# A change to a kernel

A Trainium2 kernel in raw Bass for eight cores. Each change is traced through the code before it is run; then its result is given, and at the end why.

## The inputs

From the reference program:

~~~python
D_MODEL = 2048
BATCH = 8
SEQ = 2048
DEPTH = 1
D_MIX = D_MODEL
HEAD_DIM = 64
D_ATTN = D_MIX // 2
N_Q_HEADS = D_ATTN // HEAD_DIM
N_KV_HEADS = 4
Q_PER_KV = N_Q_HEADS // N_KV_HEADS
D_KV = N_KV_HEADS * HEAD_DIM
WINDOW = 128
BLOCK = 128
ROPE_THETA = 10000.0
D_SSM = D_MIX - D_ATTN
SSM_GROUP = 16
N_SSM_GROUPS = D_SSM // SSM_GROUP
SSM_STATE = 64
D_IN = D_ATTN + 2 * D_KV + D_SSM
D_FF = ((8 * D_MODEL // 3 + 255) // 256) * 256
RMS_EPS = 1e-6
kernel_name = 'hymba_swa_sink_s5_sandwich_block'
def setup_inputs(seed: int = 0) -> dict:
    key = jax.random.key(seed)
    ks = jax.random.split(key, 24)
    f32 = jnp.float32
    def nrm(k, shape, scale):
        return jax.random.normal(k, shape, f32) * scale
    def gain(k, width):
        return 1.0 + nrm(k, (DEPTH, width), 0.05)
    G, N, P = N_SSM_GROUPS, SSM_STATE, SSM_GROUP
    x = nrm(ks[0], (BATCH, SEQ, D_MODEL), 1.0)
    positions = jnp.tile(jnp.arange(SEQ, dtype=jnp.int32)[None, :], (BATCH, 1))
    return {
        'x': x,
        'positions': positions,
        'g_pre_mix': gain(ks[1], D_MODEL),
        'w_in': nrm(ks[2], (DEPTH, D_MODEL, D_IN), D_MODEL ** -0.5),
        'sinks': nrm(ks[3], (DEPTH, N_Q_HEADS), 1.0),
        'a_re': -0.5 + nrm(ks[4], (DEPTH, G, N), 0.01),
        'a_im': math.pi * jnp.arange(N, dtype=f32)[None, None, :] + nrm(ks[5], (DEPTH, G, N), 0.01),
        'log_dt': jax.random.uniform(ks[6], (DEPTH, G), f32, math.log(1e-3), math.log(1e-1)),
        'b_re': nrm(ks[7], (DEPTH, G, N, P), (2 * P) ** -0.5),
        'b_im': nrm(ks[8], (DEPTH, G, N, P), (2 * P) ** -0.5),
        'c_re': nrm(ks[9], (DEPTH, G, P, N), (2 * N) ** -0.5),
        'c_im': nrm(ks[10], (DEPTH, G, P, N), (2 * N) ** -0.5),
        'd_skip': nrm(ks[11], (DEPTH, G, P), 1.0),
        'w_glu': nrm(ks[12], (DEPTH, D_SSM, D_SSM), D_SSM ** -0.5),
        'b_glu': nrm(ks[13], (DEPTH, D_SSM), 0.01),
        'g_attn_out': gain(ks[14], D_ATTN),
        'g_ssm_out': gain(ks[15], D_SSM),
        'w_o': nrm(ks[16], (DEPTH, D_MIX, D_MODEL), D_MIX ** -0.5),
        'g_post_mix': gain(ks[17], D_MODEL),
        'g_pre_ffn': gain(ks[18], D_MODEL),
        'w_gate': nrm(ks[19], (DEPTH, D_MODEL, D_FF), D_MODEL ** -0.5),
        'w_up': nrm(ks[20], (DEPTH, D_MODEL, D_FF), D_MODEL ** -0.5),
        'w_down': nrm(ks[21], (DEPTH, D_FF, D_MODEL), D_FF ** -0.5),
        'g_post_ffn': gain(ks[22], D_MODEL),
    }
~~~

## The kernel

This version passes the check below. Parts that the changes do not touch are left out, as marked.

~~~python
import sys
import math
import heapq
import numpy as np
from contextlib import ExitStack
import concourse.bass as bass
import concourse.mybir as mybir
from concourse.bass_utils import run_bass_kernel_spmd
F32 = mybir.dt.float32
BF16 = mybir.dt.bfloat16
I32 = mybir.dt.int32
AF = mybir.ActivationFunctionType
ALU = mybir.AluOpType
AX = mybir.AxisListType
BASE = 17408
GRAN = 32
ESZ = {F32: 4, BF16: 2, I32: 4}
N_SP_SEMS = 44
N_SW_SEMS = 24
TABLE_US = 1.4
SET_OF = {AF.Exp: (6, 0), AF.Ln: (6,), AF.Sin: (18,), AF.Silu: (18,), AF.Gelu_apprx_tanh: (11,), AF.Tanh: (0, 11, 18)}
SET_NAME = {0: "exp_and_others", 6: "natural_log_exp_and_others", 18: "silu_and_others", 11: "gelu_apprx_tanh_and_others"}
# ... lines 23 to 25 left out
    def __init__(self):
        self.deps = {}
        self.rdeps = []
        self.dma = False
        self.sem = None
        self.val = 0
        self.prev = None
        self.signal = False
        self.aset = None
        self.nb = 0
        self.load = None
class Eng:
    def __init__(self, P, name):
        self.P = P
        self.name = name
    def __getattr__(self, method):
        P, name = self.P, self.name
        def call(*args, **kw):
            return P.record(name, method, args, kw)
        return call
def _free(ap):
    n = 1
    for s, c in ap.ap[1:]:
        n *= c
    return n
def ap_bytes(ap):
    n = 1
    for s, c in ap.ap:
        n *= c
    return n * ESZ[ap.dtype]
class Prog:
# ... lines 57 to 63 left out
        self.prio = 0.0
        self.exp0 = False
        self.tag = ""
        self.V = Eng(self, "vector")
        self.A = Eng(self, "scalar")
        self.G = Eng(self, "gpsimd")
        self.T = Eng(self, "tensor")
# ... lines 71 to 112 left out
        op.prio = self.prio
# ... lines 114 to 125 left out
    def group(self):
        P = self
        class G:
            def __enter__(s):
                P.cur = P.begin("tensor")
                return P.cur
            def __exit__(s, *a):
                P.cur = None
        return G()
    def _dep(self, op, d, raw):
        if d is op:
            return
        if d.eng == op.eng and not d.dma:
            if op.eng == "tensor" or (not raw and not op.dma and not STRICT):
                op.deps.setdefault(d.idx, 0)
                return
        op.deps[d.idx] = 1
# ... lines 143 to 211 left out
    def record(self, eng, method, args, kw):
# ... lines 213 to 224 left out
        return op
    def dma(self, out, in_, q="sync", rk=(), wk=(), cast=False, **kw):
        op = self.begin(q)
        op.dma = True
        kw = dict(kw, out=out, in_=in_)
        op.calls.append(("dma_start", (), kw))
        self.track(op, (), kw, "dma")
        self.touch(op, [("d", k) for k in rk], 0xFF, False)
        self.touch(op, [("d", k) for k in wk], 0xFF, True)
        nb = max(ap_bytes(out), ap_bytes(in_))
        tr = kw.get("transpose")
        op.dur = (1.5 if tr else 0.6) if q == "sync" else 1.0
        op.nb = nb / (200.0 if tr else 250.0) / 1000.0
        return op
    def pick(self, st):
        return st[0]
# ... lines 241 to 330 left out
    def emit(self):
# ... lines 332 to 380 left out
        with ExitStack() as st:
            sems = {e: st.enter_context(nc.semaphore("es_" + e)) for e in self.order}
            for pl in pools.values():
                for s in pl:
                    sems[s] = st.enter_context(nc.semaphore("d_%s%d" % s))
# ... lines 386 to 412 left out
PE_SLACK = 0.6
SLACK = 0.2
SWITCH_PRIO = 400.0
STRICT = True
D = 2048
L = 2048
NT = 16
DFF = 5632
NFC = 44
EPS = 1e-6
INV2PI = 1.0 / (2.0 * math.pi)
TWO_PI = 2.0 * math.pi * (1.0 - 2e-7)
MAGIC = 12582912.0
KB = 1024
C_INVF = 0
C_SINK = 32
C_GSSM = 48
C_BGLU = 56
C_ARA = 64
C_AIA = 96
C_LDA = 128
C_KT = 160
C_DSK = 177
NSM = 241
GPRIO = 405.0
APR = 10.0
ADV = 0.0
LOOK = 2
def build_nc():
    nc = bass.Bass("TRN2", target_bir_lowering=False)
    def din(name, shape, dt=F32):
        return nc.dram_tensor(name, list(shape), dt, kind="ExternalInput").ap()
    def dscr(name, shape, dt):
        return nc.dram_tensor(name, list(shape), dt, kind="Internal").ap()
# ... lines 447 to 451 left out
    gvecs = din("gvecs", [5, D])
# ... lines 453 to 460 left out
    out = nc.dram_tensor("out", [L, D], F32, kind="ExternalOutput").ap()
    hscr = dscr("hscr", [L, D], F32)
    ffscr = dscr("ffscr", [1024, D], F32)
# ... lines 464 to 466 left out
    def sb(nm, off, shape, dt):
        cnt[0] += 1
        return nc.alloc_sbuf_tensor_at("%s.%d" % (nm, cnt[0]), list(shape), dt, offset=BASE + off)
    def cap(t, off, dims):
        return bass.AP(tensor=t, offset=off, ap=[list(d) for d in dims])
    P = Prog(nc)
    V, A, G, T = P.V, P.A, P.G, P.T
    with ExitStack() as st:
        ps = st.enter_context(nc.psum_tensor("ps", [128, 8, 512], F32))
        psb = ps[:, :, :].bitcast(BF16)
        XN = 0
        QO = 64 * KB
        KVO = 96 * KB
        WSO = 114 * KB
        SO = 146 * KB
        CO = 198 * KB
# ... lines 483 to 507 left out
        def col(n=1):
            c = scol[0]
            scol[0] = (c + 8) % 64
            return stat[:, c:c + n, 0]
# ... lines 512 to 515 left out
        P.prio = -1000.0
# ... lines 517 to 519 left out
        xs = [sb("xs", SO + 24 * KB + 4 * KB * i, [128, 2048], BF16) for i in range(2)]
        w_in_v = w_in.rearrange("(c p) n -> p c n", p=128)
        def load_w(slot, c0, rk=(), wk=()):
            for i in range(2):
                P.dma(ws[slot][:, 8 * i:8 * i + 8, :], w_in_v[:, 8 * i:8 * i + 8, c0:c0 + 512], q="gpsimd", rk=rk,
                      wk=[(k, i) for k in wk])
# ... lines 526 to 530 left out
        load_w(0, 1536, wk=("wu",))
        V.tensor_copy(out=identb[:, :], in_=idf[:, :])
        V.tensor_scalar(out=negib[:, :], in0=idf[:, :], scalar1=-1.0, scalar2=None, op0=ALU.mult)
# ... lines 534 to 537 left out
        V.tensor_reduce(out=ngs[:, :], in_=sm[:, C_SINK:C_SINK + 16].rearrange("p (a b) -> p a b", a=4), axis=AX.X,
                        op=ALU.max, negate=True)
        V.tensor_scalar(out=hb[:, :], in0=sm[:, C_BGLU:C_BGLU + 8], scalar1=0.5, scalar2=None, op0=ALU.mult)
        def rstd(r, ms, k=0):
            A.activation(out=r, in_=ms, func=AF.Ln, bias=epsb[:, k:k + 1])
            A.activation(out=r, in_=r, func=AF.Exp, scale=-0.5)
        def frac(dst, src, tmp):
            V.tensor_scalar(out=tmp, in0=src, scalar1=MAGIC, scalar2=MAGIC, op0=ALU.add, op1=ALU.subtract)
            V.tensor_tensor(out=dst, in0=src, in1=tmp, op=ALU.subtract)
# ... lines 547 to 566 left out
        P.prio = -500.0
        for tt in range(NT):
            xnorm(tt)
        load_w(1, 2048)
        P.prio = 50.0
# ... lines 572 to 574 left out
        V.tensor_copy(out=posf[:, :], in_=posi[:, :])
        V.tensor_tensor(out=rt0[:, :, :], in0=cap(posf, 0, [[16, 128], [1, 16], [0, 32]]),
                        in1=cap(sm, C_INVF, [[NSM, 128], [0, 16], [1, 32]]), op=ALU.mult)
        V.tensor_scalar(out=rt0[:, :, :], in0=rt0[:, :, :], scalar1=INV2PI, scalar2=None, op0=ALU.mult)
        frac(rt2[:, :, :], rt0[:, :, :], rt1[:, :, :])
        A.activation(out=rt0[:, :, :], in_=rt2[:, :, :], func=AF.Abs)
        A.activation(out=snT[:, :, 1, :], in_=rt2[:, :, :], func=AF.Sin, scale=TWO_PI)
        A.activation(out=snT[:, :, 0, :], in_=rt2[:, :, :], func=AF.Sin, scale=-TWO_PI)
        A.activation(out=cosT[:, :, :], in_=rt0[:, :, :], func=AF.Sin, scale=-TWO_PI, bias=pih[:, :])
        P.prio = -100.0
        PR = QO
# ... lines 586 to 590 left out
        LP = sb("LP", PR + 14336, [128, 2, 544], F32)
        TT_ = [sb("TT", PR + 18688 + 2304 * i, [128, 576], F32) for i in range(4)]
        Kst = sb("Kst", PR + 27904, [128, 8, 128], BF16)
        sv = [sb("sv", PR + 29952 + 128 * i, [128, 32], F32) for i in range(12)]
        RO = SO + 32 * KB
# ... lines 596 to 602 left out
        ARA, AIA, LDA = (sm[:, c:c + 32] for c in (C_ARA, C_AIA, C_LDA))
        dtA, marg, thp, nr, den, f1, f2, fre, fim, den2, f3, f4 = [s[:, :] for s in sv[:12]]
        dt_t, marg_t, thp_t, fre_t, fim_t = sv[0], sv[1], sv[2], sv[7], sv[8]
        A.activation(out=dtA, in_=LDA, func=AF.Exp)
        V.tensor_tensor(out=marg, in0=ARA, in1=dtA, op=ALU.mult)
        V.scalar_tensor_tensor(out=thp, in0=AIA, scalar=INV2PI, in1=dtA, op0=ALU.mult, op1=ALU.mult)
        t0, t1, t2, t3 = [cap(t, 0, [[576, 128], [32, 17], [1, 32]]) for t in TT_]
        kbc = cap(sm, C_KT, [[NSM, 128], [1, 17], [0, 32]])
        V.tensor_tensor(out=t0, in0=cap(marg_t, 0, [[32, 128], [0, 17], [1, 32]]), in1=kbc, op=ALU.mult)
        A.activation(out=t0, in_=t0, func=AF.Exp)
        V.tensor_tensor(out=t1, in0=cap(thp_t, 0, [[32, 128], [0, 17], [1, 32]]), in1=kbc, op=ALU.mult)
        frac(t1, t1, t2)
        V.tensor_copy(out=f8[:, :], in_=TT_[1][:, 512:544])
        V.tensor_copy(out=rho8[:, :], in_=TT_[0][:, 512:544])
        A.activation(out=t2, in_=t1, func=AF.Abs)
        A.activation(out=t3, in_=t1, func=AF.Sin, scale=TWO_PI)
        A.activation(out=t2, in_=t2, func=AF.Sin, scale=-TWO_PI, bias=pih[:, :])
        LPr = LP[:, 0, :].rearrange("p (k q) -> p k q", q=32)
        LPi = LP[:, 1, :].rearrange("p (k q) -> p k q", q=32)
        V.tensor_tensor(out=LPr, in0=t0, in1=t2, op=ALU.mult)
        V.tensor_tensor(out=LPi, in0=t0, in1=t3, op=ALU.mult)
        lre, lim = LP[:, 0, 288:320], LP[:, 1, 288:320]
        V.tensor_scalar(out=nr, in0=lre, scalar1=-1.0, scalar2=None, op0=ALU.add)
        V.tensor_tensor(out=den, in0=ARA, in1=ARA, op=ALU.mult)
        V.tensor_tensor(out=den2, in0=AIA, in1=AIA, op=ALU.mult)
        V.tensor_tensor(out=den, in0=den, in1=den2, op=ALU.add)
        V.reciprocal(out=den, in_=den)
        V.tensor_tensor(out=f1, in0=nr, in1=ARA, op=ALU.mult)
        V.tensor_tensor(out=f2, in0=lim, in1=AIA, op=ALU.mult)
        V.tensor_tensor(out=f1, in0=f1, in1=f2, op=ALU.add)
        V.tensor_tensor(out=fre, in0=f1, in1=den, op=ALU.mult)
        V.tensor_tensor(out=f3, in0=lim, in1=ARA, op=ALU.mult)
        V.tensor_tensor(out=f4, in0=nr, in1=AIA, op=ALU.mult)
        V.tensor_tensor(out=f3, in0=f3, in1=f4, op=ALU.subtract)
        V.tensor_tensor(out=fim, in0=f3, in1=den, op=ALU.mult)
        def v16(ap_):
            return ap_.rearrange("p (q n) -> p q n", n=16)
# ... lines 640 to 643 left out
        V.tensor_tensor(out=u0, in0=Br, in1=frb, op=ALU.mult)
        V.tensor_tensor(out=u1, in0=Bi, in1=fib, op=ALU.mult)
        V.tensor_tensor(out=v16(Bb[:, 0, :]), in0=u0, in1=u1, op=ALU.subtract)
        V.tensor_tensor(out=u0, in0=Bi, in1=frb, op=ALU.mult)
        V.tensor_tensor(out=u1, in0=Br, in1=fib, op=ALU.mult)
        V.tensor_tensor(out=v16(Bb[:, 1, :]), in0=u0, in1=u1, op=ALU.add)
        A.activation(out=Bh[:, :, :], in_=Bb[:, :, :], func=AF.Copy)
        A.activation(out=Cf[:, 1, :], in_=Cf[:, 1, :], func=AF.Copy, scale=-1.0)
        def prep(b):
            q0 = 4 * b
            def lk(ri, k0, nk):
                return cap(LP, 544 * ri + 32 * k0 + q0, [[1088, 128], [1, 4], [32, nk], [0, 16]])
            def bc(t, ri, nk):
                return cap(t, 512 * ri + 16 * q0, [[1024, 128], [16, 4], [0, nk], [1, 16]])
            def o(t, nk):
                return cap(t, 0, [[576, 128], [16 * nk, 4], [16, nk], [1, 16]])
            def oA(ri):
                return cap(A1s[b % 2], 128 * ri, [[1024, 128], [256, 4], [16, 8], [1, 16]])
            def oC(ri):
                return cap(CLs[b % 3], 144 * ri, [[1152, 128], [288, 4], [16, 9], [1, 16]])
# ... lines 664 to 692 left out
        def bank3():
            bk = pj[0] % 3
            pj[0] += 1
            return bk
        def proj_u(h):
            sl = ws[h % 2]
            for tb in range(4):
                for blk in range(4):
                    bk = bank3()
                    with P.group():
                        for c in range(16):
                            T.matmul(ps[:, bk, :], lhsT=sl[:, c, blk * 128:(blk + 1) * 128],
                                     rhs=xnT[:, c, tb * 512:(tb + 1) * 512], start=(c == 0), stop=(c == 15))
                    A.activation(out=ust[:, blk, :, tb * 64:(tb + 1) * 64],
                                 in_=ps[:, bk, :].rearrange("p (c j) -> p j c", j=8), func=AF.Copy)
            for blk in range(4):
                c0 = (4 * h + blk) * 128
                P.dma(uscr[:, c0:c0 + 128, :].rearrange("j p c -> p j c"), ust[:, blk, :, :], wk=[("u", 4 * h + blk)])
        RK = WSO + 16 * KB
        rbuf = []
        for o_ in (RK, RK + 3072):
# ... lines 714 to 718 left out
        nh_ = [0]
        def load_h(segs, rk=()):
            w = wh[nh_[0] % 2]
            nh_[0] += 1
            o_ = 0
            for c0, n in segs:
                P.dma(w[:, :, o_:o_ + n], w_in_v[:, :, c0:c0 + n], q="gpsimd", rk=rk)
                o_ += n
            return w
        def rope(bk, tt):
            rr, rA, rB = rbuf[tt % 2]
            A.activation(out=rr[:, :], in_=ps[:, bk, 0:256], func=AF.Copy)
            V.tensor_tensor(out=rA[:, :], in0=rr[:, :], in1=cap(cosT, tt * 32, [[512, 128], [0, 8], [1, 32]]), op=ALU.mult)
            rv = rB[:, :].rearrange("p (h t d) -> p h t d", t=2, d=32)
            pv = rr[:, :].rearrange("p (h t d) -> p h t d", t=2, d=32)
            for t_ in range(2):
                G.tensor_tensor(out=rv[:, :, t_, :], in0=pv[:, :, 1 - t_, :],
                                in1=cap(snT, tt * 64 + 32 * t_, [[1024, 128], [0, 4], [1, 32]]), op=ALU.mult)
        def proj_h(kind, w, i0=0):
            for tt in range(NT):
# ... lines 739 to 753 left out
                else:
                    E_ = G if i0 < 4 else V
# ... lines 756 to 768 left out
        def ssm_tab(q):
            y, k = ytmp[q % 2], ktmp[q % 2]
            tf, tb_ = tabF[q % 2], tabB[q % 2]
            A.activation(out=y[:, :], in_=ctab[:, :], func=AF.Copy, scale=f8[:, q:q + 1])
            G.tensor_scalar(out=k[:, :], in0=y[:, :], scalar1=MAGIC, scalar2=MAGIC, op0=ALU.add, op1=ALU.subtract)
            G.tensor_tensor(out=y[:, :], in0=y[:, :], in1=k[:, :], op=ALU.subtract)
            A.activation(out=k[:, :], in_=y[:, :], func=AF.Abs)
            A.activation(out=tf[:, 1, :], in_=y[:, :], func=AF.Sin, scale=TWO_PI)
            A.activation(out=tf[:, 0, :], in_=k[:, :], func=AF.Sin, scale=-TWO_PI, bias=pih[:, :])
            A.activation(out=tb_[:, 1, :], in_=y[:, :], func=AF.Sin, scale=TWO_PI)
            A.activation(out=tb_[:, 2, :], in_=y[:, :], func=AF.Sin, scale=-TWO_PI)
            A.activation(out=tb_[:, 0, :], in_=k[:, :], func=AF.Sin, scale=-TWO_PI, bias=pih[:, :])
        def ssm_pair(q):
# ... lines 782 to 787 left out
            AT, CL, KT, U = A1Ts[b8 % 3], CLs[b8 % 3], KTs[b8 % 3], uring[b8 % 2]
            tf, tb_ = tabF[q % 2], tabB[q % 2]
            pa, pb = pab[q % 2]
            R = Rb
# ... lines 792 to 833 left out
        zraw = [sb("zraw", SO + 32 * KB + 4096 * i, [128, 8, 256], BF16) for i in range(2)]
        zT = [sb("zT", SO + 16 * KB * (1 - h), [128, 8, 1024], BF16) for h in range(2)]
        wglu = [sb("wglu", o_, [128, 4, 1024], BF16) for o_ in (WSO, WSO + 24 * KB)]
        sgb = sb("sgb", SO + 48 * KB, [128, 512], F32)
        sqb = [sb("sqb", SO + 50 * KB + 1024 * i, [128, 512], BF16) for i in range(2)]
        def zconv():
            for b in range(8):
                zr = zraw[b % 2]
                P.dma(zr[:, :, :], zscr[:, b * 128:(b + 1) * 128, :].rearrange("j p c -> p j c"),
                      rk=[("z", b, j) for j in range(8)], wk=[("zr", b)])
                for h in range(2):
                    bk = 4 + 2 * h
                    with P.group():
                        for k in range(4):
                            T.matmul(ps[:, bk + k // 2, (k % 2) * 256:(k % 2) * 256 + 256], lhsT=identb[:, :],
                                     rhs=zr[:, 2 * k:2 * k + 2, h * 128:(h + 1) * 128], start=True, stop=True)
                    A.activation(out=zT[h][:, b, :].rearrange("p (c j) -> p c j", j=8),
                                 in_=ps[:, bk:bk + 2, :].rearrange("p a (j c) -> p c (a j)", c=128), func=AF.Gelu_apprx_tanh)
        def glu():
            n = 0
            for tb in range(4):
                zt = zT[tb // 2]
                zs = slice((tb % 2) * 512, (tb % 2) * 512 + 512)
                ts_ = slice(tb * 512, (tb + 1) * 512)
                for e8 in range(8):
                    bk = (0, 1, 4)[n % 3]
                    sg, sq = (sgb[:, :], ps[:, bk, :])[n % 2], sqb[n % 2]
                    n += 1
                    with P.group():
                        for c in range(8):
                            T.matmul(ps[:, bk, :], lhsT=wglu[c // 4][:, c % 4, e8 * 128:(e8 + 1) * 128], rhs=zt[:, c, zs],
                                     start=(c == 0), stop=(c == 7))
                    A.activation(out=sg, in_=ps[:, bk, :], func=AF.Tanh, scale=0.5, bias=hb[:, e8:e8 + 1])
                    V.scalar_tensor_tensor(out=M1[:, e8, ts_], in0=sg, scalar=1.0, in1=zt[:, e8, zs], op0=ALU.add,
                                           op1=ALU.mult)
                    if e8 % 4 == 0:
                        G.tensor_tensor(out=sq[:, :], in0=M1[:, e8, ts_], in1=M1[:, e8, ts_], op=ALU.mult)
                    else:
                        A.activation(out=sq[:, :], in_=M1[:, e8, ts_], func=AF.Square)
                    with P.group():
                        T.matmul(ps[:, 5, :], lhsT=onesb[:, :], rhs=sq[:, :], start=(e8 == 0), stop=(e8 == 7))
                rstd(rbc[:, :], ps[:, 5, :], 1)
# ... lines 876 to 878 left out
        AO = SO + 32 * KB
        Pb = [sb("Pb", o_, [128, 4, 2, 128], BF16) for o_ in (AO, AO + 2048, AO + 14 * KB)]
        PT = [sb("PT", AO + 4096 + 2048 * i, [128, 8, 128], BF16) for i in range(2)]
        attn = sb("attn", AO + 8192, [128, 1024], F32)
        anb = sb("anb", AO + 12288, [128, 1024], BF16)
        def attention(tt):
            tsl = slice(tt * 128, (tt + 1) * 128)
            s_ = ast[tt % 2]
            for a in range(2):
                for b in range(2):
                    j = 2 * a + b
                    rows = slice(64 * b, 64 * b + 64)
                    pb_, pt_ = Pb[(4 * tt + j) % 3], PT[j % 2]
                    sb0 = 2 + 2 * (j % 2) if tt >= LOOK else 2
                    with P.group():
                        for i in range(4):
                            T.matmul(ps[:, sb0 + i // 2, (i % 2) * 256:(i % 2) * 256 + 256], lhsT=qT[rows, 4 * a + i, tsl],
                                     rhs=kT[rows, a, tt * 128:tt * 128 + 256], start=True, stop=True)
                    sc = ps[:, sb0:sb0 + 2, :]
                    mx, nm = s_[:, j:j + 1], s_[:, 4 + j:5 + j]
                    V.tensor_reduce(out=mx, in_=sc, axis=AX.XY, op=ALU.max, negate=True)
                    V.tensor_scalar(out=nm, in0=mx, scalar1=0.125, scalar2=ngs[:, j:j + 1], op0=ALU.mult, op1=ALU.min)
                    A.activation(out=pb_[:, :, :, :].rearrange("p (a b) k q -> p a (b k q)", a=2), in_=sc, func=AF.Exp, bias=nm,
                                 scale=0.125)
                    G.affine_select(out=pb_[:, :, 0, :], in_=pb_[:, :, 0, :], pattern=[[0, 4], [1, 128]],
                                    compare_op=ALU.is_gt, fill=0.0, base=0, channel_multiplier=-1)
                    G.affine_select(out=pb_[:, :, 1, :], in_=pb_[:, :, 1, :], pattern=[[0, 4], [-1, 128]],
                                    compare_op=ALU.is_ge, fill=0.0, base=0, channel_multiplier=1)
                    P.dma(pt_[:, :, :], pb_[:, :, :, :].rearrange("p a b c -> p (a b c)"), transpose=True)
                    with P.group():
                        for i in range(4):
                            for kb in range(2):
# ... lines 911 to 914 left out
                V.tensor_tensor(out=sev, in0=sm[:, C_SINK + 8 * a:C_SINK + 8 * a + 8].rearrange("p (j i) -> p j i", j=2),
                                in1=cap(s_, 4 + 2 * a, [[48, 128], [1, 2], [0, 4]]), op=ALU.add)
                A.activation(out=se, in_=se, func=AF.Exp)
                po = ps[:, 6:8, 0:260].rearrange("p b (i d) -> p b i d", d=65)
                dn = s_[:, 24 + 8 * a:32 + 8 * a]
                V.tensor_tensor(out=dn.rearrange("p (j i) -> p j i", j=2), in0=po[:, :, :, 64], in1=sev, op=ALU.add)
                V.reciprocal(out=dn, in_=dn)
                V.tensor_tensor(out=attn[:, a * 512:(a + 1) * 512].rearrange("p (b i d) -> p b i d", b=2, d=64),
                                in0=po[:, :, :, 0:64], in1=cap(s_, 24 + 8 * a, [[48, 128], [4, 2], [1, 4], [0, 64]]), op=ALU.mult)
            ms, r = col(), col()
            A.activation(out=anb[:, :], in_=attn[:, :], func=AF.Square, scale=1.0 / 32.0, accum_out=ms)
            rstd(r, ms)
            A.activation(out=attn[:, :], in_=attn[:, :], func=AF.Copy, scale=r)
            G.tensor_tensor(out=anb[:, :], in0=attn[:, :], in1=gat[:, :], op=ALU.mult)
            P.dma(qT[:, :, tsl], anb[:, :], transpose=True)
        Wo = [sb("Wo", o_, [128, 2, 2048], BF16) for o_ in (0, 8 * KB, 16 * KB, 24 * KB, WSO + 8 * KB, WSO + 16 * KB, SO + 16 * KB,
                                                            SO + 24 * KB)]
        xr = sb("xr", SO, [128, 2048], F32)
        Ab = sb("Ab", SO + 8 * KB, [128, 2048], F32)
        gpm = sb("gpm", WSO, [128, 2048], F32)
        gpf = sb("gpf", WSO + 24 * KB, [128, 2048], F32)
        hn = sb("hn", SO + 48 * KB, [128, 2048], BF16)
        hnT = sb("hnT", 32 * KB, [128, 16, 2048], BF16)
        w_o_v = w_o.rearrange("(c p) n -> p c n", p=128)
        def load_wo(k):
            for i in range(2):
                P.dma(Wo[k][:, :, i * 1024:(i + 1) * 1024], w_o_v[:, 2 * k:2 * k + 2, i * 1024:(i + 1) * 1024], q="gpsimd",
                      rk=[("zr", b) for b in range(8)])
        junk = [sb("junk", CO + 4096 + 1024 * i, [128, 512], BF16) for i in range(2)]
        def oproj(tt):
            tsl = slice(tt * 128, (tt + 1) * 128)
            P.dma(xr[:, :], x[tt * 128:(tt + 1) * 128, :])
            ss = col(4)
            for cb in range(4):
                cs = slice(cb * 512, (cb + 1) * 512)
                for h in range(2):
                    with P.group():
                        for c in range(8 * h, 8 * h + 8):
                            l_ = qT[:, c, tsl] if c < 8 else M1[:, c - 8, tsl]
                            T.matmul(ps[:, cb % 2, :], lhsT=l_, rhs=Wo[c // 2][:, c % 2, cs], start=(c == 0), stop=(c == 15))
                A.activation(out=junk[cb % 2][:, :], in_=ps[:, cb % 2, :], func=AF.Square, scale=1.0 / math.sqrt(D),
                             accum_out=ss[:, cb:cb + 1])
                V.tensor_tensor(out=Ab[:, cs], in0=ps[:, cb % 2, :], in1=gpm[:, cs], op=ALU.mult)
            ms, r = col(), col()
            V.tensor_reduce(out=ms, in_=ss, axis=AX.X, op=ALU.add)
            rstd(r, ms)
            V.scalar_tensor_tensor(out=xr[:, :], in0=Ab[:, :], scalar=r, in1=xr[:, :], op0=ALU.mult, op1=ALU.add)
            P.dma(hscr[tsl, :], xr[:, :], wk=[("h", tt)])
            m2, r2 = col(), col()
            A.activation(out=hn[:, :], in_=xr[:, :], func=AF.Square, scale=1.0 / math.sqrt(D), accum_out=m2)
            rstd(r2, m2)
            V.scalar_tensor_tensor(out=hn[:, :], in0=xr[:, :], scalar=r2, in1=gpf[:, :], op0=ALU.mult, op1=ALU.mult)
            P.dma(hnT[:, :, tsl], hn[:, :], transpose=True)
        WA = [KVO, SO + 32 * KB]
        wgt = [sb("wgt", o_, [128, 16, 256], BF16) for o_ in WA]
        wup = [sb("wup", o_ + 8 * KB, [128, 16, 256], BF16) for o_ in WA]
        wdn = [sb("wdn", WA[i // 4] + 4 * KB * (i % 4), [128, 4, 512], BF16) for i in range(8)]
        gpo = sb("gpo", 16 * KB, [128, 2048], F32)
        ev = [sb("ev", 24 * KB + 2048 * i, [128, 512], F32) for i in range(4)]
        ho = [112 * KB, CO, CO + 2 * KB] + [114 * KB + 2 * KB * i for i in range(32)] + [2 * KB * i for i in range(8)] + [SO + 48 * KB]
        hid = [sb("hid", o_, [128, 1024], BF16) for o_ in ho]
        hf = sb("hf", 32 * KB, [128, 16, 1024], F32)
        hf2 = sb("hf2", 32 * KB, [128, 8, 2048], F32)
        hring = [sb("hring", o_, [128, 2048], F32) for o_ in [24 * KB] + [WSO + 8 * KB * i for i in range(4)] + [WA[0]]]
        wg_v = w_gate.rearrange("(c p) n -> p c n", p=128)
        wu_v = w_up.rearrange("(c p) n -> p c n", p=128)
        wd_v = w_down.rearrange("(f p) n -> p f n", p=128)
        nd = [0]
        ne = [0]
        fss = sb("fss", c1 + 1536, [128, 16, 4], F32)
        def gate_up(blk):
            for s in range(22):
                wg, wu = wgt[(s + blk) % 2], wup[(s + blk) % 2]
                P.dma(wg[:, :, :], wg_v[:, :, s * 256:(s + 1) * 256], q="gpsimd")
                P.dma(wu[:, :, :], wu_v[:, :, s * 256:(s + 1) * 256], q="gpsimd", wk=[("gu", blk, s)])
                for f in range(2):
                    fc = 2 * s + f
                    b0 = 4 * (fc % 2)
                    for k, w in ((0, wg), (2, wu)):
                        for tb in range(2):
                            t0_ = blk * 1024 + tb * 512
                            with P.group():
                                for c in range(16):
                                    T.matmul(ps[:, b0 + k + tb, :], lhsT=w[:, c, f * 128:(f + 1) * 128],
                                             rhs=hnT[:, c, t0_:t0_ + 512], start=(c == 0), stop=(c == 15))
                    for tb in range(2):
                        sg = ev[ne[0] % 4]
                        ne[0] += 1
                        A.activation(out=sg[:, :], in_=ps[:, b0 + tb, :], func=AF.Silu)
                        V.tensor_tensor(out=hid[fc][:, tb * 512:(tb + 1) * 512], in0=sg[:, :], in1=ps[:, b0 + 2 + tb, :],
                                        op=ALU.mult)
        def load_dn(f, cs):
            w = wdn[nd[0] % 8]
            nd[0] += 1
            P.dma(w[:, :, :], wd_v[:, 4 * f:4 * f + 4, cs], q="gpsimd")
            return w
        def down(blk):
            for db in range(4):
                cs = slice(db * 512, (db + 1) * 512)
                last = 5 if blk == 1 and db == 3 else 9
                for fq in range(last + 1):
                    chunk = [load_dn(f, cs) for f in (range(last, 11) if fq == last else (fq,))]
                    for t in range(8):
                        with P.group():
                            for k, w in enumerate(chunk):
                                for f4 in range(4):
                                    fc = 4 * (fq + k) + f4
                                    T.matmul(ps[:, t, :], lhsT=hid[fc][:, t * 128:(t + 1) * 128], rhs=w[:, f4, :],
                                             start=(fc == 0), stop=(fc == NFC - 1))
                        if fq != last:
                            continue
                        tt = 8 * blk + t
                        if blk == 0:
                            e_ = ev[ne[0] % 4]
                            ne[0] += 1
                            V.tensor_tensor(out=e_[:, :], in0=ps[:, t, :], in1=gpo[:, cs], op=ALU.mult)
                            P.dma(ffscr[t * 128:(t + 1) * 128, cs], e_[:, :], wk=[("f", t, db)])
                            A.activation(out=ps[:, t, :], in_=ps[:, t, :], func=AF.Square, scale=1.0 / math.sqrt(D),
                                         accum_out=fss[:, tt, db:db + 1])
                            continue
                        A.activation(out=junk[t % 2][:, :], in_=ps[:, t, :], func=AF.Square, scale=1.0 / math.sqrt(D),
                                     accum_out=fss[:, tt, db:db + 1])
                        V.tensor_tensor(out=hf2[:, t, cs], in0=ps[:, t, :], in1=gpo[:, cs], op=ALU.mult)
                        if db == 3:
                            epi1(t)
        def rs_of(tt):
            ms, r = col(), col()
            V.tensor_reduce(out=ms, in_=fss[:, tt, :], axis=AX.X, op=ALU.add)
            rstd(r, ms)
            return r
        def epi0(t):
            k = t % 2
            fb, hb2 = hf[:, 4 * k:4 * k + 4, 0:512], hf[:, 8 + 4 * k:12 + 4 * k, 0:512]
            rows = slice(t * 128, (t + 1) * 128)
            P.dma(fb, ffscr[rows, :].rearrange("p (a n) -> p a n", a=4), rk=[("f", t, db) for db in range(4)] + [("gu", 1, 3 + 2 * t)])
            P.dma(hb2, hscr[rows, :].rearrange("p (a n) -> p a n", a=4), rk=[("h", t)])
            r = rs_of(t)
            V.scalar_tensor_tensor(out=fb, in0=fb, scalar=r, in1=hb2, op0=ALU.mult, op1=ALU.add)
            P.dma(out[rows, :].rearrange("p (a n) -> p a n", a=4), fb)
        def epi1(t):
            tt = 8 + t
            h_ = hring[t % 6]
            rows = slice(tt * 128, (tt + 1) * 128)
            P.dma(h_[:, :], hscr[rows, :], rk=[("h", tt)])
            r = rs_of(tt)
            cs = slice(0, 1408)
            V.scalar_tensor_tensor(out=hf2[:, t, cs], in0=hf2[:, t, cs], scalar=r, in1=h_[:, cs], op0=ALU.mult, op1=ALU.add)
            P.dma(out[rows, cs], hf2[:, t, cs])
            cs = slice(1408, 2048)
            A.activation(out=hf2[:, t, cs], in_=hf2[:, t, cs], func=AF.Copy, scale=r)
            G.tensor_tensor(out=hf2[:, t, cs], in0=hf2[:, t, cs], in1=h_[:, cs], op=ALU.add)
            P.dma(out[rows, cs], hf2[:, t, cs])
        P.prio = 0.0
        proj_u(0)
        P.prio = 100.0
        proj_u(1)
        for b in range(3):
            P.prio = -90.0 if b == 0 else 5.0 + b
            prep(b)
        for q in range(32):
            P.prio = 10.0 + q
            ssm_pair(q)
            if q % 4 == 3 and q < 20:
                P.prio = q - 4.0
                prep(q // 4 + 3)
        V.memset(kT[:, :, 0:128], 0.0)
        V.memset(v1[:, 0, :, :], 0.0)
        V.memset(v1[:, 1:17, :, 64:65], 1.0)
        ur = [("ur", 1, j) for j in range(8)]
        P.prio = 200.0
        proj_h("v", load_h(((1280, 256),), ur))
        P.prio = 210.0
        proj_h("k", load_h(((1024, 256),), ur))
        for a in range(4):
            P.prio = 220.0 + 10 * a
            c0 = 512 * (a // 2) + 128 * (a % 2)
            proj_h("q", load_h(((c0, 128), (c0 + 256, 128))), 2 * a)
        P.prio = 255.0
        wgv = w_glu.rearrange("(c p) n -> p c n", p=128)
        for i in (1, 0):
            P.dma(wglu[i][:, :, :], wgv[:, 4 * i:4 * i + 4, :], q="gpsimd")
        P.prio = 215.0
        zconv()
        P.prio = 400.0
        P.dma(gat[:, :], gvecs[4:5, 0:1024].partition_broadcast(128))
        P.exp0 = True
        P.prio = GPRIO
        glu()
        for tt in range(LOOK):
            P.prio = 400.0 + APR * tt
            attention(tt)
        P.exp0 = False
        for k in range(8):
            load_wo(k)
        P.prio = 500.0
        P.dma(gpm[:, :], gvecs[1:2, :].partition_broadcast(128))
        P.dma(gpf[:, :], gvecs[2:3, :].partition_broadcast(128))
        for tt in range(NT):
            P.prio = 510.0 + 10 * tt - ADV
            if tt + LOOK < NT:
                attention(tt + LOOK)
            P.prio = 515.0 + 10 * tt
            oproj(tt)
        P.prio = 700.0
        P.dma(gpo[:, :], gvecs[3:4, :].partition_broadcast(128))
        P.prio = 800.0
        gate_up(0)
        down(0)
        P.prio = 900.0
        gate_up(1)
        P.prio = 1000.0
        for t in range(8):
            epi0(t)
        P.prio = 900.0
        down(1)
        ms_ = P.schedule()
        P.emit()
    return nc
def _host_layouts(inp):
    f32 = np.float32
    sm = np.zeros((128, NSM), f32)
    half = 32
    sm[:, C_INVF:C_INVF + 32] = (np.float32(10000.0) ** (-np.arange(half, dtype=f32) / np.float32(half))).astype(f32)[None, :]
    sm[:, C_SINK:C_SINK + 16] = inp["sinks"][0][None, :]
    sm[:, C_GSSM:C_GSSM + 8] = inp["g_ssm_out"][0].reshape(8, 128).T
    sm[:, C_BGLU:C_BGLU + 8] = inp["b_glu"][0].reshape(8, 128).T
    sm[:, C_KT:C_KT + 17] = np.concatenate([np.arange(7, -1, -1), np.arange(0, 9)]).astype(f32)[None, :]
    sm[:, C_DSK:C_DSK + 64] = np.tile(inp["d_skip"][0].T, (8, 1))
    a_re, a_im, ldt = inp["a_re"][0], inp["a_im"][0], inp["log_dt"][0]
    b2 = np.zeros((128, 2, 32, 16), f32)
    c2 = np.zeros((128, 2, 32, 16), f32)
    for b in range(2):
        rows = slice(64 * b, 64 * b + 64)
        sm[rows, C_ARA:C_ARA + 32] = a_re[b::2, :].T
        sm[rows, C_AIA:C_AIA + 32] = a_im[b::2, :].T
        sm[rows, C_LDA:C_LDA + 32] = np.broadcast_to(ldt[b::2][None, :], (64, 32))
        b2[rows, 0] = inp["b_re"][0][b::2].transpose(1, 0, 2)
        b2[rows, 1] = inp["b_im"][0][b::2].transpose(1, 0, 2)
        c2[rows, 0] = inp["c_re"][0][b::2].transpose(2, 0, 1)
        c2[rows, 1] = inp["c_im"][0][b::2].transpose(2, 0, 1)
    gv = np.zeros((5, D), f32)
    gv[0] = inp["g_pre_mix"][0]
# ... lines 1157 to 1160 left out
    return {
        "smalls": sm, "gvecs": gv, "ident": np.eye(128, dtype=f32),
        "ctab": np.broadcast_to(np.arange(256, dtype=f32)[None, :], (128, 256)).copy(),
        "b2": b2.reshape(128, 2, 512), "c2": c2.reshape(128, 2, 512),
# ... lines 1165 to 1168 left out
def kernel(**inputs):
    inp = {k: np.asarray(v) for k, v in inputs.items()}
    shared = _host_layouts(inp)
    nc = build_nc()
    in_maps = []
    for c in range(8):
        m = dict(shared)
        m["x"] = np.ascontiguousarray(inp["x"][c])
        m["pos"] = np.ascontiguousarray(inp["positions"][c].astype(np.int32).reshape(16, 128).T)
        in_maps.append(m)
    res = run_bass_kernel_spmd(nc, in_maps, core_ids=list(range(8)))
    return np.stack([np.asarray(r["out"], dtype=np.float32) for r in res.results], axis=0)
~~~

## The check

Each version is built for the chip and then run in the instruction-level simulator with its race detector on. The run must end, and the outputs must be finite and agree with the reference within bounds. A version can fail by a data race, a semaphore race, a deadlock, NaN or inf, wrong values, a read of memory that it has not written, or a refusal by the build. The simulator fills memory that was never written with NaN and refuses most reads of bytes that still belong to an earlier tile.

## Change 1, to the kernel above

~~~diff
--- before.py
+++ after.py
@@ -965,50 +965,106 @@
             rstd(r2, m2)
             V.scalar_tensor_tensor(out=hn[:, :], in0=xr[:, :], scalar=r2, in1=gpf[:, :], op0=ALU.mult, op1=ALU.mult)
             P.dma(hnT[:, :, tsl], hn[:, :], transpose=True)
-        WA = [KVO, SO + 32 * KB]
-        wgt = [sb("wgt", o_, [128, 16, 256], BF16) for o_ in WA]
-        wup = [sb("wup", o_ + 8 * KB, [128, 16, 256], BF16) for o_ in WA]
-        wdn = [sb("wdn", WA[i // 4] + 4 * KB * (i % 4), [128, 4, 512], BF16) for i in range(8)]
-        gpo = sb("gpo", 16 * KB, [128, 2048], F32)
-        ev = [sb("ev", 24 * KB + 2048 * i, [128, 512], F32) for i in range(4)]
-        ho = [112 * KB, CO, CO + 2 * KB] + [114 * KB + 2 * KB * i for i in range(32)] + [2 * KB * i for i in range(8)] + [SO + 48 * KB]
+        HT = 32 * KB
+        raw = [[sb("raw", o_, [128, 16, 256], BF16) for o_ in oo] for oo in ((96 * KB, 8 * KB), (96 * KB, 176 * KB))]
+        wsm = [[sb("wsm", o_, [128, 5, 8, 128], BF16) for o_ in oo] for oo in ((104 * KB, 16 * KB), (104 * KB, 184 * KB))]
+        xe = [[sb("xe", o_ * KB, [128, 8, 512], BF16) for o_ in oo] for oo in ((178, 186, 0), (0, 8, 16))]
+        wdn = [sb("wdn", o_ * KB, [128, 4, 512], BF16) for o_ in (176, 180, 184, 188, 96, 100, 104, 108)]
+        EVO = ((198, 200, 122, 124, 26, 28, 30, 176, 194, 196), (198, 200, 122, 124, 194, 196, 24, 26, 28, 30))
+        ev = [[sb("ev", o_ * KB, [128, 512], F32) for o_ in oo] for oo in EVO]
+        gpos = [sb("gpo", o_ * KB, [128, 2048], F32) for o_ in (0, 194)]
+        ho = [126 * KB + 2 * KB * i for i in range(25)] + [114 * KB + 2 * KB * i for i in range(4)]
+        ho += [HT + 4 * KB * i + 2 * KB for i in range(15)]
         hid = [sb("hid", o_, [128, 1024], BF16) for o_ in ho]
-        hf = sb("hf", 32 * KB, [128, 16, 1024], F32)
-        hf2 = sb("hf2", 32 * KB, [128, 8, 2048], F32)
-        hring = [sb("hring", o_, [128, 2048], F32) for o_ in [24 * KB] + [WSO + 8 * KB * i for i in range(4)] + [WA[0]]]
+        hf = sb("hf", HT, [128, 16, 1024], F32)
+        hfl = [sb("hfl", o_ * KB, [128, 4, 512], F32) for o_ in (0, 8, 16, 24)]
+        hring = [sb("hring", o_ * KB, [128, 4, 512], F32) for o_ in (96, 126, 134, 142, 150, 158)]
+        xscr = dscr("xscr", [128, 16, 1024], BF16)
         wg_v = w_gate.rearrange("(c p) n -> p c n", p=128)
         wu_v = w_up.rearrange("(c p) n -> p c n", p=128)
         wd_v = w_down.rearrange("(f p) n -> p f n", p=128)
-        nd = [0]
+        nd = [4]
         ne = [0]
         fss = sb("fss", c1 + 1536, [128, 16, 4], F32)
+        def hft(t):
+            return hf[:, 4 * t:4 * t + 4, 0:512] if t < 4 else hfl[t - 4][:, :, :]
+        def next_ev(blk, lo=0):
+            n = len(ev[blk]) - lo
+            ne[0] += 1
+            return ev[blk][lo + ne[0] % n][:, :]
+        XB = ((hnT[:, 0:8, 0:512], hnT[:, 0:8, 512:1024]), (hnT[:, 8:16, 0:512], hnT[:, 8:16, 512:1024]))
+        def xspill():
+            for i in range(4):
+                P.dma(xscr[:, 4 * i:4 * i + 4, :], hnT[:, 4 * i:4 * i + 4, 1024:2048], wk=[("xs", i)])
+        def xload():
+            for i in range(4):
+                P.dma(hnT[:, 4 * i:4 * i + 4, 0:1024], xscr[:, 4 * i:4 * i + 4, :], rk=[("xs", i)])
+        def xcomb(blk):
+            n1, n2, n3 = [t[:, :, :] for t in xe[blk]]
+            (b11, b12), (b21, b22) = XB
+            def half(o_, i0, i1, op):
+                for h in range(2):
+                    hs = slice(4 * h, 4 * h + 4)
+                    V.tensor_tensor(out=o_[:, hs, :], in0=i0[:, hs, :], in1=i1[:, hs, :], op=op)
+            half(n2, b11, b12, ALU.add)
+            half(b12, b12, b22, ALU.subtract)
+            half(n1, b21, b11, ALU.subtract)
+            half(b21, b21, b22, ALU.add)
+            half(n3, b11, b22, ALU.add)
+        pbk = [0]
+        def product(lhs, rhs):
+            bk = pbk[0] % 8
+            pbk[0] += 1
+            with P.group():
+                for c in range(8):
+                    T.matmul(ps[:, bk, :], lhsT=lhs(c), rhs=rhs[:, c, :], start=(c == 0), stop=(c == 7))
+            return ps[:, bk, :]
+        def unit(blk, u, w_v, s):
+            par = (u + blk) % 2
+            r, m = raw[blk][par], wsm[blk][par]
+            P.dma(r[:, :, :], w_v[:, :, s * 256:(s + 1) * 256], q="gpsimd", wk=[("gu", blk, u)])
+            a11, a21 = r[:, 0:8, 0:128], r[:, 0:8, 128:256]
+            a12, a22 = r[:, 8:16, 0:128], r[:, 8:16, 128:256]
+            V.tensor_tensor(out=m[:, 0, :, :], in0=a11, in1=a22, op=ALU.add)
+            V.tensor_tensor(out=m[:, 1, :, :], in0=a21, in1=a11, op=ALU.subtract)
+            V.tensor_tensor(out=m[:, 2, :, :], in0=a21, in1=a22, op=ALU.add)
+            V.tensor_tensor(out=m[:, 3, :, :], in0=a11, in1=a12, op=ALU.add)
+            G.tensor_tensor(out=m[:, 4, :, :], in0=a12, in1=a22, op=ALU.subtract)
+            n1, n2, n3 = xe[blk]
+            (b11, b12), (b21, b22) = XB
+            c21, c12, c11, c22 = [next_ev(blk) for _ in range(4)]
+            A.activation(out=c21, in_=product(lambda c: r[:, 8 + c, 128:256], n1), func=AF.Copy)
+            A.activation(out=c12, in_=product(lambda c: r[:, c, 0:128], b12), func=AF.Copy)
+            G.tensor_tensor(out=c11, in0=c21, in1=c12, op=ALU.add)
+            V.tensor_tensor(out=c11, in0=c11, in1=product(lambda c: m[:, 0, c, :], n3), op=ALU.add)
+            V.tensor_tensor(out=c21, in0=c21, in1=product(lambda c: m[:, 2, c, :], b11), op=ALU.add)
+            G.tensor_tensor(out=c22, in0=c11, in1=c21, op=ALU.subtract)
+            V.tensor_tensor(out=c12, in0=c12, in1=product(lambda c: m[:, 3, c, :], b22), op=ALU.add)
+            G.tensor_tensor(out=c11, in0=c11, in1=c12, op=ALU.subtract)
+            V.tensor_tensor(out=c22, in0=c22, in1=product(lambda c: m[:, 1, c, :], n2), op=ALU.add)
+            V.tensor_tensor(out=c11, in0=c11, in1=product(lambda c: m[:, 4, c, :], b21), op=ALU.add)
+            return c21, c12, c11, c22
         def gate_up(blk):
             for s in range(22):
-                wg, wu = wgt[(s + blk) % 2], wup[(s + blk) % 2]
-                P.dma(wg[:, :, :], wg_v[:, :, s * 256:(s + 1) * 256], q="gpsimd")
-                P.dma(wu[:, :, :], wu_v[:, :, s * 256:(s + 1) * 256], q="gpsimd", wk=[("gu", blk, s)])
-                for f in range(2):
-                    fc = 2 * s + f
-                    b0 = 4 * (fc % 2)
-                    for k, w in ((0, wg), (2, wu)):
-                        for tb in range(2):
-                            t0_ = blk * 1024 + tb * 512
-                            with P.group():
-                                for c in range(16):
-                                    T.matmul(ps[:, b0 + k + tb, :], lhsT=w[:, c, f * 128:(f + 1) * 128],
-                                             rhs=hnT[:, c, t0_:t0_ + 512], start=(c == 0), stop=(c == 15))
-                    for tb in range(2):
-                        sg = ev[ne[0] % 4]
-                        ne[0] += 1
-                        A.activation(out=sg[:, :], in_=ps[:, b0 + tb, :], func=AF.Silu)
-                        V.tensor_tensor(out=hid[fc][:, tb * 512:(tb + 1) * 512], in0=sg[:, :], in1=ps[:, b0 + 2 + tb, :],
-                                        op=ALU.mult)
+                if blk == 1 and s % 3 != 2 and s < 12:
+                    sv_ = P.prio
+                    P.prio = sv_ + 100.0
+                    epi0(2 * (s // 3) + s % 3, 2 * s)
+                    P.prio = sv_
+                sg = unit(blk, 2 * s, wg_v, s)
+                for g in sg:
+                    A.activation(out=g, in_=g, func=AF.Silu)
+                up = unit(blk, 2 * s + 1, wu_v, s)
+                for k, (f, t) in enumerate(((1, 0), (0, 1), (0, 0), (1, 1))):
+                    V.tensor_tensor(out=hid[2 * s + f][:, 512 * t:512 * t + 512], in0=sg[k], in1=up[k], op=ALU.mult)
         def load_dn(f, cs):
             w = wdn[nd[0] % 8]
             nd[0] += 1
             P.dma(w[:, :, :], wd_v[:, 4 * f:4 * f + 4, cs], q="gpsimd")
             return w
         def down(blk):
+            gpo = gpos[blk]
+            P.dma(gpo[:, :], gvecs[3:4, :].partition_broadcast(128))
             for db in range(4):
                 cs = slice(db * 512, (db + 1) * 512)
                 last = 5 if blk == 1 and db == 3 else 9
@@ -1025,16 +1081,15 @@
                             continue
                         tt = 8 * blk + t
                         if blk == 0:
-                            e_ = ev[ne[0] % 4]
-                            ne[0] += 1
-                            V.tensor_tensor(out=e_[:, :], in0=ps[:, t, :], in1=gpo[:, cs], op=ALU.mult)
-                            P.dma(ffscr[t * 128:(t + 1) * 128, cs], e_[:, :], wk=[("f", t, db)])
+                            e_ = next_ev(0)
+                            V.tensor_tensor(out=e_, in0=ps[:, t, :], in1=gpo[:, cs], op=ALU.mult)
+                            P.dma(ffscr[t * 128:(t + 1) * 128, cs], e_, wk=[("f", t, db)])
                             A.activation(out=ps[:, t, :], in_=ps[:, t, :], func=AF.Square, scale=1.0 / math.sqrt(D),
                                          accum_out=fss[:, tt, db:db + 1])
                             continue
                         A.activation(out=junk[t % 2][:, :], in_=ps[:, t, :], func=AF.Square, scale=1.0 / math.sqrt(D),
                                      accum_out=fss[:, tt, db:db + 1])
-                        V.tensor_tensor(out=hf2[:, t, cs], in0=ps[:, t, :], in1=gpo[:, cs], op=ALU.mult)
+                        V.tensor_tensor(out=hft(t)[:, db, :], in0=ps[:, t, :], in1=gpo[:, cs], op=ALU.mult)
                         if db == 3:
                             epi1(t)
         def rs_of(tt):
@@ -1042,11 +1097,11 @@
             V.tensor_reduce(out=ms, in_=fss[:, tt, :], axis=AX.X, op=ALU.add)
             rstd(r, ms)
             return r
-        def epi0(t):
+        def epi0(t, u):
             k = t % 2
-            fb, hb2 = hf[:, 4 * k:4 * k + 4, 0:512], hf[:, 8 + 4 * k:12 + 4 * k, 0:512]
+            fb, hb2 = hf[:, 4 * k:4 * k + 4, 512:1024], hf[:, 8 + 4 * k:12 + 4 * k, 512:1024]
             rows = slice(t * 128, (t + 1) * 128)
-            P.dma(fb, ffscr[rows, :].rearrange("p (a n) -> p a n", a=4), rk=[("f", t, db) for db in range(4)] + [("gu", 1, 3 + 2 * t)])
+            P.dma(fb, ffscr[rows, :].rearrange("p (a n) -> p a n", a=4), rk=[("f", t, db) for db in range(4)] + [("gu", 1, u)] * (u > 0))
             P.dma(hb2, hscr[rows, :].rearrange("p (a n) -> p a n", a=4), rk=[("h", t)])
             r = rs_of(t)
             V.scalar_tensor_tensor(out=fb, in0=fb, scalar=r, in1=hb2, op0=ALU.mult, op1=ALU.add)
@@ -1055,15 +1110,14 @@
             tt = 8 + t
             h_ = hring[t % 6]
             rows = slice(tt * 128, (tt + 1) * 128)
-            P.dma(h_[:, :], hscr[rows, :], rk=[("h", tt)])
+            P.dma(h_[:, :, :], hscr[rows, :].rearrange("p (a n) -> p a n", a=4), rk=[("h", tt)])
             r = rs_of(tt)
-            cs = slice(0, 1408)
-            V.scalar_tensor_tensor(out=hf2[:, t, cs], in0=hf2[:, t, cs], scalar=r, in1=h_[:, cs], op0=ALU.mult, op1=ALU.add)
-            P.dma(out[rows, cs], hf2[:, t, cs])
-            cs = slice(1408, 2048)
-            A.activation(out=hf2[:, t, cs], in_=hf2[:, t, cs], func=AF.Copy, scale=r)
-            G.tensor_tensor(out=hf2[:, t, cs], in0=hf2[:, t, cs], in1=h_[:, cs], op=ALU.add)
-            P.dma(out[rows, cs], hf2[:, t, cs])
+            o_ = hft(t)
+            V.scalar_tensor_tensor(out=o_[:, 0:3, :], in0=o_[:, 0:3, :], scalar=r, in1=h_[:, 0:3, :], op0=ALU.mult, op1=ALU.add)
+            P.dma(out[rows, 0:1536].rearrange("p (a n) -> p a n", a=3), o_[:, 0:3, :])
+            A.activation(out=o_[:, 3, :], in_=o_[:, 3, :], func=AF.Copy, scale=r)
+            G.tensor_tensor(out=o_[:, 3, :], in0=o_[:, 3, :], in1=h_[:, 3, :], op=ALU.add)
+            P.dma(out[rows, 1536:2048], o_[:, 3, :])
         P.prio = 0.0
         proj_u(0)
         P.prio = 100.0
@@ -1116,16 +1170,18 @@
             P.prio = 515.0 + 10 * tt
             oproj(tt)
         P.prio = 700.0
-        P.dma(gpo[:, :], gvecs[3:4, :].partition_broadcast(128))
+        xcomb(0)
+        xspill()
         P.prio = 800.0
         gate_up(0)
+        P.prio = 790.0
+        xload()
+        P.prio = 850.0
+        xcomb(1)
+        P.prio = 800.0
         down(0)
         P.prio = 900.0
         gate_up(1)
-        P.prio = 1000.0
-        for t in range(8):
-            epi0(t)
-        P.prio = 900.0
         down(1)
         ms_ = P.schedule()
         P.emit()
~~~

### Trace

1. The hunks, in order.
 - Buffers: `wgt`, `wup`, `hf2` and the single `gpo` go. `raw`, `wsm`, `xe`, per-block `ev`, `gpos`, `hfl`, a new `hring`, new `ho` offsets and DRAM `xscr` come; `nd` starts at 4.
 - New `xspill`, `xload`, `xcomb`, `product` and `unit`: a 7-product block scheme using all 8 PSUM banks.
 - `gate_up` calls `unit` twice per `s`, and `epi0` inside block 1.
 - `down` loads `gpos[blk]` itself; its block 0 epilogue takes `next_ev(0)`.
 - `epi0` moves to the 512:1024 columns of `hf`; `epi1` uses `hft(t)`.
 - Main sequence: `xcomb(0)`, `xspill`, `gate_up(0)`, `xload`, `xcomb(1)`, `down(0)`, `gate_up(1)`, `down(1)`.

2. Is the algebra right? `xcomb` gives n2 = b11+b12, b12' = b12−b22, n1 = b21−b11, b21' = b21+b22, n3 = b11+b22. n2 reads b12 before it is replaced, and n1 reads b21 before it is replaced. In `unit`, M4 = a22·n1 goes to c21 and M3 = a11·b12' to c12. c11 = M4+M3+M1, and c21 = M4+M2. c22 = c11−c21 = M1+M3−M2, then +M6. c12 = M3+M5. c11 then becomes M1+M4−M5, and +M7. All four equal the block product. The returned order (c21, c12, c11, c22) matches `((1, 0), (0, 1), (0, 0), (1, 1))`. Closed.

3. Are the operands legal? Each `V.tensor_tensor` that reads a product has one PSUM input and one SBUF input. The `G.tensor_tensor` lines in `unit` read only `ev` and `raw` and write SBUF, so none of their operands is in PSUM. Each product writes 512 fp32 columns, one bank, with `start=(c == 0)`. Closed.

4. Sizes of the block 0 layout, in KB: `raw` 8 (96–104, 8–16), `wsm` 10 (104–114, 16–26), `xe` 8 (178–186, 186–194, 0–8), `ev` 2 each (198, 200, 122, 124, 26, 28, 30, 176, 194, 196). `hid` 0–24 occupy 126–176, 25–28 occupy 114–122, and 29–43 the upper 2 KB halves of `hnT` chunks 0–14. The count is 25+4+15 = 44 = NFC. No two live ranges meet in `gate_up(0)`. `xspill`, recorded before it, copies the upper halves out first. How `track` orders aliases is in lines left out; what follows uses the recorded order, the order in which dependencies have to be honoured.

5. Does the `ev` ring of 10 hold two units? `sg` takes 4 and `up` takes 4, 8 ≤ 10, and the next unit's writes are recorded after the `hid` multiplies. Closed.

6. Does the block 0 `ev` ring stay clear of `down(0)`'s weights? `wdn` is 4 KB per slot at 176, 180, 184, 188, 96, 100, 104, 108. Slot 0 is 176–180, and `ev[0][7]` is 176–178. `nd` starts at 4 and each db loads 11 chunks.
 - db 0: values 4..14. The last chunk is f = 9, 10, in values 13, 14, slots 5, 6.
 - db 1: values 15..25. f = 9 has value 24, slot 0; f = 10 has value 25, slot 1.
 `ne` after `gate_up(0)` is 44 units × 4 = 176, and `next_ev` increments before indexing.
 - db 0: ne 177..184, indices 7, 8, 9, 0, 1, 2, 3, 4. Index 7 comes at t = 0, when slots 5 and 6 are live; harmless.
 - db 1: ne 185..192, indices 5, 6, 7, 8, 9, 0, 1, 2. Index 7 comes at t = 2.
 At fq = last in db 1 the loop over t runs matmuls that read `w[:, f4, :]` from slot 0, then the epilogue. At t = 2, `V.tensor_tensor(out=e_, in0=ps[:, t, :], in1=gpo[:, cs], op=ALU.mult)` writes 512 fp32 over 176–178, which hold f4 = 0 and 1 of that weight chunk. At t = 3..7 the matmuls for fc = 36 and 37 read those bytes as bf16 weights. No reload lies between. This is a fault in program order.

7. What values does that give? Each fp32 word is read as two bf16 numbers. The upper one is an ordinary value; the lower one is effectively random mantissa bits. About 1 in 256 random 16-bit patterns has exponent field 255, an infinity or NaN; many others are near 1e38. With 512 words in each of 128 partitions, hundreds of such operands reach the contraction. An infinity or NaN in the moving operand makes its output column NaN or infinite for rows t = 3..7. Those reach `ffscr`, and `fss` spreads them over the row.

8. Is `xe[1]` safe from recording `xcomb(1)` until `gate_up(1)`? `xe[1]` is at 0, 8, 16, so n1 of block 1 occupies 0–8. The first lines of `down(0)` are `gpo = gpos[blk]` and `P.dma(gpo[:, :], gvecs[3:4, :].partition_broadcast(128))`, with `gpos[0]` at offset 0 and 2048 × 4 = 8 KB, again 0–8. The recorded order is `xcomb(1)` writes n1, `down(0)` loads gains over it, `gate_up(1)` reads n1 in `product(lambda c: r[:, 8 + c, 128:256], n1)`. Nothing rewrites n1 between. So every M4 in block 1 multiplies by gains seen as bf16. A gain is 1 + 0.05·normal; its low 16 bits are random, so about 8 of 2048 low halves have exponent 255. M4 enters c21 and c11, so NaN or infinity reaches the hidden values of block 1 as well.
 If the scheduler instead moved the load ahead of `xcomb(1)`, `down(0)` would read n1 as gains; there is no order in which both tenants survive.

9. Remaining places, briefly. `xload` writes the lower halves while `hid` 29–43 keep the upper ones; disjoint. `epi0` runs at s = 0, 1, 3, 4, 6, 7, 9, 10 for t = 0..7, before `hid` 29 is first written at s = 14; its upper halves are free once `down(0)` ends. In `down(1)` nd starts at 48; db 3 uses 81..91, and f = 5..10 take slots 6, 7, 0, 1, 2, 3. `hring` at 96–104 covers slots 4 and 5, already consumed. `hring` 126–166 covers `hid` 0–19, and the last chunk reads fc ≥ 20. `hft` for t < 4 uses lower halves, free after `gate_up(1)`. These close.

10. Could the two faults show as a race or a deadlock? The overlapping writes and reads are between engines, and dependencies follow the recorded order, so the accesses are ordered and only the contents are wrong. The bytes have been written, so no unwritten read is involved. Finite wrong values would need no exponent-255 pattern among thousands of random halves. The forecast is that step 6 is met first, in `down(0)` at db 1, t = 3, and step 8 follows in `gate_up(1)`: non-finite numbers on the way and in the output.

Verdict before the run: it produces NaN or inf (chance of passing: 3 in 100).

### Result

The version read memory that it had not written, or went out of bounds.

~~~text
RuntimeError: Attempt to read data for sbuf tensor wdn.151_193 (id: 156) accessed memory that's potentially conflicting with
  - ev.166_208 (line 469, 
~~~

## Trying a fix

Step 6 found this fault: `wdn.151` is `wdn` slot 0, and `ev.166`, fifteen allocations later, is `ev[0][7]`, both at 176 KB. The cut message does not show which read failed. This repair keeps that slot out of `down(0)`; the same patch must also separate the tenants of 0 to 8 KB named in step 8.

~~~diff
--- before.py
+++ after.py
@@ -971,7 +971,7 @@
         xe = [[sb("xe", o_ * KB, [128, 8, 512], BF16) for o_ in oo] for oo in ((178, 186, 0), (0, 8, 16))]
         wdn = [sb("wdn", o_ * KB, [128, 4, 512], BF16) for o_ in (176, 180, 184, 188, 96, 100, 104, 108)]
-        EVO = ((198, 200, 122, 124, 26, 28, 30, 176, 194, 196), (198, 200, 122, 124, 194, 196, 24, 26, 28, 30))
+        EVO = ((176, 194, 196, 198, 200, 122, 124, 26, 28, 30), (198, 200, 122, 124, 194, 196, 24, 26, 28, 30))
         ev = [[sb("ev", o_ * KB, [128, 512], F32) for o_ in oo] for oo in EVO]
-        gpos = [sb("gpo", o_ * KB, [128, 2048], F32) for o_ in (0, 194)]
+        gpos = [sb("gpo", o_ * KB, [128, 2048], F32) for o_ in (194, 194)]
         ho = [126 * KB + 2 * KB * i for i in range(25)] + [114 * KB + 2 * KB * i for i in range(4)]
         ho += [HT + 4 * KB * i + 2 * KB for i in range(15)]
@@ -1082,5 +1082,5 @@
                         tt = 8 * blk + t
                         if blk == 0:
-                            e_ = next_ev(0)
+                            e_ = next_ev(0, 5)
                             V.tensor_tensor(out=e_, in0=ps[:, t, :], in1=gpo[:, cs], op=ALU.mult)
                             P.dma(ffscr[t * 128:(t + 1) * 128, cs], e_, wk=[("f", t, db)])
~~~

`down(0)` then rotates over 122, 124, 26, 28 and 30 KB, clear of `wdn`, `hid` and `xe[1]`. Its gains occupy 194 to 202 KB, whose five-slot prefix is excluded from that rotation, so n1 of block 1 survives. `gate_up(0)` keeps ten slots. Reuse of 194 to 202 KB follows recorded order. The remaining risks are a third overlap, the `gu` token read before its write, and the rounding of the seven-product scheme. Chance of passing: 85 in 100.

The patched version passed the check.

The run confirms that the three changed lines, in two hunks, pass together; none was tested alone, and no chip was used. By the code the patch cures both overlaps and keeps the seven-product scheme. It gives up five of ten slots for `e_`, and block 0's gains now wait for `ev` slots at 194 to 202 KB. "whose five-slot prefix is excluded" is inexact: four of those five slots cover that range; the fifth is at 176 KB. Recorded-order reuse rests on left-out lines.

## Why change 1 failed

The rule comes from the message and the stated check: most reads through one tensor of bytes last written through another are refused, and this read of `wdn` was. Step 6 has the counts. Before the change `ev` sat at 24 to 32 KB, apart from `wdn`, and `gpo` at 16 to 24 KB, apart from the activations.

The code's recorded order puts the overwrite before the reads of the same weight chunk, so a chip would multiply by damaged weights (not run).

The trace in hindsight. The forecast missed the outcome, though step 6 found the cause, with slot 0, index 7 and t = 3 correctly counted. Step 10 says rightly that the bytes had been written, but it draws the wrong outcome from that: the checker refuses bytes that now belong to `ev`, before any number is judged. Step 8 is false in "there is no order in which both tenants survive": gains load, all of `down(0)`, then `xcomb(1)` would spare both, though it is not the recorded order. Step 8's fault itself stands by the code: `gpos[0]` and `xe[1][0]` share 0 to 8 KB. The patched version lacks it, with gains at 194 to 202 KB. The failing run stopped at a read of `wdn`, and its cut message names nothing of that fault. The NaN estimates of steps 7 and 8 stay not run. Ordering rested on left-out `track` and `schedule`.

To carry over. When a scratch ring and a weight ring share an address, run both counters through every pass and test each scratch write against the weights loaded before it and still to be read after it. With such an overlap, expect this checker to refuse the read for its owner before the values matter.
